# A change to a kernel

A Trainium2 kernel in Tile. Each change is traced through the code before it is run; then its result is given, and at the end why.

## The inputs

From the reference program:

~~~python
D_MODEL = 1024
BATCH = 1
SEQ = 2048
DEPTH = 1
HEAD_DIM = 64
D_MIX = D_MODEL
RG_WIDTH = 3 * D_MIX // 8
HG_WIDTH = 3 * D_MIX // 8
SC_WIDTH = D_MIX - RG_WIDTH - HG_WIDTH
RG_HEADS = RG_WIDTH // HEAD_DIM
HG_HEADS = HG_WIDTH // HEAD_DIM
RG_CONV = 4
SC_CONV = 3
FFN_CONV = 3
RG_C = 8.0
HG_CHUNK = 64
D_FF = 2816
PLE_DIM = 256
EPS = 1e-6
PROJ_SIZES = [RG_WIDTH, RG_WIDTH,
              HG_WIDTH, HG_WIDTH, HG_WIDTH, HG_WIDTH,
              SC_WIDTH, SC_WIDTH, SC_WIDTH]
N_PROJ = sum(PROJ_SIZES)
PROJ_SPLITS = [int(s) for s in np.cumsum(PROJ_SIZES)[:-1]]
kernel_name = 'hymba_style_rglru_hgrn2_shortconv_hybrid'
_drawn_inputs = setup_inputs
def setup_inputs(seed: int = 0) -> dict:
    key = jax.random.key(seed)
    ks = jax.random.split(key, 24)
    n = jax.random.normal
    f32 = jnp.float32
    u = jax.random.uniform(ks[10], (DEPTH, RG_WIDTH), f32, 0.9, 0.999)
    a0 = u ** (1.0 / RG_C)
    rg_lambda = jnp.log(a0) - jnp.log1p(-a0)
    return {
        'x': n(ks[0], (BATCH, SEQ, D_MODEL), f32),
        'p': n(ks[1], (DEPTH, BATCH, SEQ, PLE_DIM), f32),
        'norm_mix_gain': 1.0 + 0.02 * n(ks[2], (DEPTH, D_MODEL), f32),
        'w_in': n(ks[3], (DEPTH, D_MODEL, N_PROJ), f32) * D_MODEL ** -0.5,
        'rg_conv_w': n(ks[4], (DEPTH, RG_CONV, RG_WIDTH), f32) * RG_CONV ** -0.5,
        'rg_conv_b': 0.01 * n(ks[5], (DEPTH, RG_WIDTH), f32),
        'rg_w_r': n(ks[6], (DEPTH, RG_HEADS, HEAD_DIM, HEAD_DIM), f32) * HEAD_DIM ** -0.5,
        'rg_b_r': 0.01 * n(ks[7], (DEPTH, RG_HEADS, HEAD_DIM), f32),
        'rg_w_i': n(ks[8], (DEPTH, RG_HEADS, HEAD_DIM, HEAD_DIM), f32) * HEAD_DIM ** -0.5,
        'rg_b_i': 0.01 * n(ks[9], (DEPTH, RG_HEADS, HEAD_DIM), f32),
        'rg_lambda': rg_lambda,
        'hg_lower_bounds': 0.1 * n(ks[11], (DEPTH, HG_WIDTH), f32),
        'sc_conv_w': n(ks[12], (DEPTH, SC_CONV, SC_WIDTH), f32) * SC_CONV ** -0.5,
        'mix_out_gain': 1.0 + 0.02 * n(ks[13], (DEPTH, D_MIX), f32),
        'w_out': n(ks[14], (DEPTH, D_MIX, D_MODEL), f32) * D_MIX ** -0.5,
        'norm_ffn_gain': 1.0 + 0.02 * n(ks[15], (DEPTH, D_MODEL), f32),
        'ffn_w_up': n(ks[16], (DEPTH, D_MODEL, 2 * D_FF), f32) * D_MODEL ** -0.5,
        'ffn_conv_w': n(ks[17], (DEPTH, FFN_CONV, 2 * D_FF), f32) * FFN_CONV ** -0.5,
        'ffn_w_down': n(ks[18], (DEPTH, D_FF, D_MODEL), f32) * D_FF ** -0.5,
        'ple_w_proj': n(ks[19], (DEPTH, PLE_DIM, D_MODEL), f32) * PLE_DIM ** -0.5,
        'ple_w_gate': n(ks[20], (DEPTH, D_MODEL, D_MODEL), f32) * D_MODEL ** -0.5,
        'final_norm_gain': 1.0 + 0.02 * n(ks[21], (D_MODEL,), f32),
    }
def setup_inputs(seed=0):
    import zlib
    import numpy as np
    out = dict(_drawn_inputs(seed))
    spreads = {}
    factors = {'rg_b_r': 23.712,
     'rg_b_i': 8.0,
     'mix_out_gain': 4.031,
     'norm_ffn_gain': 5.063,
     'final_norm_gain': 7.536}
    for name, (base, spread) in spreads.items():
        noise = np.random.default_rng([zlib.crc32(name.encode()), seed]).standard_normal(out[name].shape)
        drawn = base * np.exp(spread * noise) if base else spread * noise
        out[name] = __import__('jax').numpy.asarray(drawn.astype(out[name].dtype))
    for name, factor in factors.items():
        out[name] = (out[name] * factor).astype(out[name].dtype)
    return out
~~~

## The kernel

This version passes the check below.

~~~python
from contextlib import ExitStack
import numpy as np
import concourse.bass as bass
import concourse.tile as tile
from concourse import mybir
from concourse._compat import with_exitstack
F32 = mybir.dt.float32
F32R = mybir.dt.float32r
I32 = mybir.dt.int32
AF = mybir.ActivationFunctionType
ALU = mybir.AluOpType
AX = mybir.AxisListType
P = 128
SEQ = 2048
NH = 2
TH = SEQ // NH
CH = 512
NC = TH // CH
D = 1024
KD = D // P
DFF = 2816
NJ = DFF // P
PLE = 256
NP = PLE // P
EPS = 1e-6
C = 64
NL = 6
KQ = KD // 2
VCOLS = [("g1", 8), ("g2", 8), ("g3", 8), ("gm", 8), ("rcw", 12), ("rcb", 3), ("rbr", 3), ("rbi", 3),
         ("lam", 3), ("hlb", 3), ("scw", 6), ("fcw", 132)]
VOFF = {}
NV = 0
for _n, _w in VCOLS:
    VOFF[_n] = NV
    NV += _w
KIDENT, KONES, KBLK = 0, 128, 129
NK = 257
@with_exitstack
def trunk(ctx, tc, xT, pT, w_in, w_out, w_up, w_down, w_pp, w_pg, wr_bd, wi_bd, vecs, consts, masks, out):
    nc = tc.nc
    cp = ctx.enter_context(tc.tile_pool(name="cp", bufs=1))
    wp = ctx.enter_context(tc.tile_pool(name="wp", bufs=3))
    bp = ctx.enter_context(tc.tile_pool(name="bp", bufs=40))
    dp = ctx.enter_context(tc.tile_pool(name="dp", bufs=1, space=bass.MemoryType.DRAM))
    sp = ctx.enter_context(tc.tile_pool(name="sp", bufs=4))
    mm = ctx.enter_context(tc.tile_pool(name="mm", bufs=2, space=bass.MemoryType.PSUM))
    sm = ctx.enter_context(tc.tile_pool(name="sm", bufs=4, space=bass.MemoryType.PSUM))
    ACT = nc.scalar.activation
    TT = nc.vector.tensor_tensor
    TS = nc.vector.tensor_scalar
    STT = nc.vector.scalar_tensor_tensor
    MUL, ADD, SUB = ALU.mult, ALU.add, ALU.subtract
    MM = nc.tensor.matmul
    uid = [0]
    last_split = [None, None]
    def nm(s):
        uid[0] += 1
        return f"{s}_{uid[0]}"
    def t4(name="t4", dt=F32):
        return bp.tile([P, TH], dt, tag="b", name=nm(name))
    def split_chunk(src, name, eng=None):
        t = t4(name, F32R)
        split(t[:, :CH], t[:, CH:], src, eng)
        return t
    def t2(name="t2"):
        return sp.tile([P, CH], F32, tag="t2", name=nm(name))
    def ps2(name="ps2"):
        return mm.tile([P, TH], F32, tag="mm", name=nm(name))
    def ps1(n=CH, name="ps1"):
        return sm.tile([P, n], F32, tag="sm", name=nm(name))
    def cks(c):
        return slice(c * CH, (c + 1) * CH)
    pools = {}
    def ftile(name, dt=F32):
        return pools["ff"].tile([P, TH], dt, tag="ff", name=nm(name))
    GROUPS = [[j, j + 1] for j in range(0, NJ - 2, 2)] + [[NJ - 2], [NJ - 1]]
    def ple_chunks(last):
        return [(0, CH), (CH, CH // 2), (CH + CH // 2, CH // 2)] if last else [(0, CH), (CH, CH)]
    def kc(w):
        return w.rearrange("p k c -> p (k c)")
    def raw_w(src):
        raw = wp.tile([P, D], F32, tag="wr", name=nm("wr"))
        dst = raw if len(src.shape) == 2 else raw.rearrange("p (a b) -> p a b", b=src.shape[2])
        nc.sync.dma_start(dst, src)
        return raw
    def whole(src, tile_of):
        raw = raw_w(src)
        hi, lo = tile_of("wh", F32R), tile_of("wl", F32R)
        split(hi, lo, raw)
        return hi, lo
    raws = {}
    QS = [slice(0, CH), slice(CH, D)]
    def raw_pair(ab):
        raw = wp.tile([P, D], F32, tag="wr", name=nm("wr"))
        for sl, src in zip(QS, ab):
            nc.sync.dma_start(raw[:, sl], src)
        return raw
    def quarter(j, i, k):
        return kc(w_up[i * NJ + j])[:, QS[k]]
    def raw_q(src):
        raw = pools["ff"].tile([P, CH], F32, tag="q", name=nm("q"), bufs=3)
        dst = raw if len(src.shape) == 2 else raw.rearrange("p (a b) -> p a b", b=src.shape[2])
        nc.sync.dma_start(dst, src)
        return raw
    def one(src):
        t = t4("wt", F32R)
        split(t[:, :CH], t[:, CH:], src)
        return t
    def sums(*key):
        raws[key] = pools["ff"].tile([P, D], F32, tag="s", name=nm("s"), bufs=1)
        return raws[key]
    def up_jobs(hf, j):
        a, b, s = (hf, j, 0), (hf, j, 1), (hf, j, 2)
        def load0():
            raws[a] = raw_pair((quarter(j, 0, 0), quarter(j, 1, 0)))
        def load1():
            raws[b] = raw_pair((quarter(j, 1, 1), quarter(j, 0, 1)))
        def s1():
            t = sums(*s)
            TT(t[:, QS[0]], raws[a][:, QS[1]], raws[b][:, QS[0]], op=ADD)
            TT(t[:, QS[1]], t[:, QS[0]], raws[a][:, QS[0]], op=SUB)
            return one(t[:, QS[0]])
        def s4():
            t = raws[s]
            TT(t[:, QS[0]], raws[b][:, QS[1]], t[:, QS[1]], op=SUB)
            return one(t[:, QS[0]])
        def s3():
            t = raws[s]
            TT(t[:, QS[1]], raws[a][:, QS[0]], raws[a][:, QS[1]], op=SUB)
            return one(t[:, QS[1]])
        if j == 0:
            return [(("f", hf, 0), load0, lambda: one(raws[a][:, QS[0]])),
                    (("f", hf, 1), None, lambda: one(raws[a][:, QS[1]])),
                    (("f", hf, 2), load1, lambda: one(raws[b][:, QS[1]])),
                    (("f", hf, 3), None, lambda: one(raws[b][:, QS[0]]))]
        return [((1, hf, j), load0, lambda: one(raws[a][:, QS[0]])),
                ((5, hf, j), load1, s1),
                ((6, hf, j), None, lambda: one(raws[s][:, QS[1]])),
                ((2, hf, j), None, lambda: one(raws[b][:, QS[1]])),
                ((3, hf, j), None, s4),
                ((7, hf, j), None, s3)]
    def last_job(hf, j):
        def load():
            raws[hf, j, 3] = raw_q(quarter(j, 1, 1))
        return (4, hf, j), load, lambda: one(raws[hf, j, 3])
    def down_jobs(hf, gi):
        js = GROUPS[gi]
        per = 4 // len(js)
        jobs = []
        for i in range(KD // per):
            def load(i=i):
                src = w_down[i * per : (i + 1) * per, :, js[0] : js[-1] + 1, :].rearrange("m p j c -> p m (j c)")
                raws[hf, gi, "d", i] = raw_q(src)
            jobs.append((("d", hf, gi, i), load, lambda i=i: one(raws[hf, gi, "d", i])))
        return jobs
    IN_UNITS = [9, 6, 12, 15, 10, 7, 13, 16, 11, 8, 14, 0, 3, 1, 4, 2, 5, 20, 22, 18, 21, 23, 19, 17]
    wlist = []
    for hf in range(NH):
        wlist += [(("in", hf, m), lambda m=m: whole(kc(w_in[m]), t4)) for m in IN_UNITS]
        wlist += [(("out", hf, c, m), lambda m=m: whole(kc(w_out[m]), t4)) for c in range(NC) for m in range(KD)]
        for j in range(NJ):
            jobs = up_jobs(hf, j)
            if j > 1:
                jobs.insert(2, last_job(hf, j - 1))
            wlist += jobs
            if j % 2 == 0 and j:
                wlist += down_jobs(hf, j // 2 - 1)
        wlist.append(last_job(hf, NJ - 1))
        for gi in range(len(GROUPS) - 2, len(GROUPS)):
            wlist += down_jobs(hf, gi)
        wlist += [(("pg", hf, t, m), lambda m=m: whole(kc(w_pg[m]), t4)) for t in range(len(ple_chunks(hf == NH - 1))) for m in range(KD)]
    wlist = [job if len(job) == 3 else (job[0], None, job[1]) for job in wlist]
    wat = {job[0]: i for i, job in enumerate(wlist)}
    wmade = {}
    wpos = [0, 0]
    def w_upto(n):
        while wpos[1] < min(n, len(wlist)):
            key, _, make = wlist[wpos[1]]
            while wpos[0] <= wpos[1]:
                load = wlist[wpos[0]][1]
                wpos[0] += 1
                if load:
                    load()
            wpos[1] += 1
            wmade[key] = make()
    def w_get(*key, ahead=2, loads=0):
        n = wat[key] + 1 + ahead
        w_upto(n)
        while wpos[0] < min(n + loads, len(wlist)):
            load = wlist[wpos[0]][1]
            wpos[0] += 1
            if load:
                load()
        return wmade.pop(key)
    def w_mlp(*key):
        return w_get(*key, ahead=3, loads=3)
    def split(hi, lo, src, eng=None):
        i = ACT(hi, src, AF.Copy)
        last_split[:] = i, (eng or nc.vector).tensor_tensor(lo, src, hi.bitcast(F32), op=SUB)
    def wsl(w, k):
        return w[0][:, k * P : (k + 1) * P], w[1][:, k * P : (k + 1) * P]
    def mm3(ps, wk, rk, start, stop, **kw):
        MM(ps, wk[0], rk[0], start=start, stop=False, **kw)
        MM(ps, wk[0], rk[1], start=False, stop=False, **kw)
        MM(ps, wk[1], rk[0], start=False, stop=stop, **kw)
    def hsl(t):
        return t[:, :CH], t[:, CH:]
    def proj_gen(ps, w, hs, order=None, k0=0, k1=KD):
        order = order or list(range(KD))
        for i in range(k0, k1):
            k = order[i]
            mm3(ps, wsl(w, k), hsl(hs[k]), i == 0, i == len(order) - 1)
            yield
    def run(g):
        for _ in g:
            pass
    kt = cp.tile([P, KBLK], F32, name="kt")
    ident = kt[:, KIDENT : KIDENT + P]
    onecol = kt[:, KONES : KONES + 1]
    blk = cp.tile([P, P], F32R, name="blk")
    ones = cp.tile([P, P], F32R, name="ones")
    vt = cp.tile([P, NV], F32, name="vt")
    def vec(name, i):
        o = VOFF[name] + i
        return vt[:, o : o + 1]
    epsc = cp.tile([P, 1], F32, name="epsc")
    class Norm:
        def __init__(self):
            self.acc = None
        def add(self, src, eng=None, big=False):
            n = src.shape[-1]
            sq = (t4("sq") if big else t2("sq"))[:, :n]
            ACT(sq, src, AF.Square)
            if self.acc is not None:
                (eng or nc.vector).tensor_tensor(self.acc, self.acc, sq, op=ADD)
            else:
                self.acc = sq
        def rstd(self):
            n = self.acc.shape[-1]
            t = t4("sqs", F32R)
            split(t[:, :n], t[:, CH : CH + n], self.acc)
            pm = ps1(n, "pm")
            MM(pm, ones, t[:, :n], start=True, stop=False)
            MM(pm, ones, t[:, CH : CH + n], start=False, stop=True)
            ACT(self.acc, pm, AF.Ln, bias=epsc)
            ACT(self.acc, self.acc, AF.Exp, scale=-0.5)
        def bcast(self):
            return self.acc
    def head_norm(y, gain, scale=1.0):
        sq = [t2("sqh") for _ in range(NC)]
        parts = []
        for c in range(NC):
            ACT(sq[c], y[:, cks(c)], AF.Square, scale=scale)
            parts.append(split_chunk(sq[c], "sqp"))
        yield
        yield
        for c in range(NC):
            pm = head_sum(parts[c], "pmh")
            ACT(sq[c], pm, AF.Ln, bias=epsc)
        for c in range(NC):
            ACT(sq[c], sq[c], AF.Exp, scale=-0.5)
            STT(y[:, cks(c)], y[:, cks(c)], gain, sq[c], op0=MUL, op1=MUL)
    def head_sum(parts, name):
        ps = ps1(name=name)
        MM(ps, blk, parts[:, :CH], start=True, stop=False)
        MM(ps, blk, parts[:, CH:], start=False, stop=True)
        return ps
    ms = cp.tile([P, 64], F32, name="ms")
    nc.vector.memset(ms, 0.0)
    lam = vt[:, VOFF["lam"] : VOFF["lam"] + 3]
    c_neg, c_y, c_s, c_s2, c_p, nc8, pc8 = (ms[:, 3 * i : 3 * i + 3] for i in range(7))
    lbw, lbs, hlb, hom = (ms[:, 24 + 3 * i : 27 + 3 * i] for i in range(4))
    g8 = ms[:, 40:43]
    def derived():
        TS(c_neg, lam, -1.0, None, op0=MUL)
        TT(c_y, lam, c_neg, op=ALU.min)
        ACT(c_y, c_y, AF.Exp)
        hl = vt[:, VOFF["hlb"] : VOFF["hlb"] + 3]
        TT(lbw, hl, hl, op=SUB)
        ACT(lbw, lbw, AF.Exp)
        nc.vector.reciprocal(lbs, lbw)
        TT(lbw, lbw, lbs, op=MUL)
        TT(hlb, lbw, lbw, op=SUB)
        TS(hom, hlb, -1.0, 1.0, op0=MUL, op1=ADD)
        TS(c_s, c_y, 2.0, None, op0=ADD)
        nc.vector.reciprocal(c_s2, c_s)
        TT(c_s, c_y, c_s2, op=MUL)
        TT(c_s2, c_s, c_s, op=MUL)
        nc.vector.memset(c_p, 1.0 / 17)
        for i in (15, 13, 11, 9, 7, 5, 3, 1):
            TT(c_p, c_p, c_s2, op=MUL)
            TS(c_p, c_p, 1.0 / i, None, op0=ADD)
        TT(c_p, c_p, c_s, op=MUL)
        TS(c_neg, c_neg, 0.0, None, op0=ALU.max)
        STT(c_p, c_p, 2.0, c_neg, op0=MUL, op1=ADD)
        TS(pc8, c_p, 8.0, None, op0=MUL)
        TS(nc8, c_p, -8.0, None, op0=MUL)
        TS(g8, vt[:, VOFF["gm"] + 3 : VOFF["gm"] + 6], 0.125, None, op0=MUL)
    utail = cp.tile([P, 3, 3], F32, name="utail")
    ctail = cp.tile([P, 2, 2], F32, name="ctail")
    ftail = cp.tile([P, 2 * NJ, 2], F32, name="ftail")
    hcar = cp.tile([P, 3], F32, name="hcar")
    scar = cp.tile([P, 3, C], F32, name="scar")
    def conv(dst, src, taps, bias, tail, first, last):
        n = len(taps)
        if bias is None:
            ACT(dst, src, AF.Copy, scale=taps[0])
        else:
            ACT(dst, src, AF.Identity, scale=taps[0], bias=bias)
        for d in range(1, n):
            STT(dst[:, d:TH], src[:, 0 : TH - d], taps[d], dst[:, d:TH], op0=MUL, op1=ADD)
            if not first:
                STT(dst[:, 0:d], tail[:, n - 1 - d : n - 1], taps[d], dst[:, 0:d], op0=MUL, op1=ADD)
        if not last:
            nc.vector.tensor_copy(tail, src[:, TH - n + 1 : TH])
    def h_apply(dst, xs, gain, pr, pool=()):
        for k in range(KD):
            s = t2("hx")
            STT(s, xs[k], vec(gain, k), pr, op0=MUL, op1=MUL)
            dst[k] = split_chunk(s, "h", nc.gpsimd if k in pool else None)
            yield
    def stats_stream(hf, c):
        n = Norm()
        for k in range(KD):
            s = t2("xs")
            nc.gpsimd.dma_start(s, xT[k, :, hf * TH + c * CH : hf * TH + (c + 1) * CH])
            n.add(s)
        n.rstd()
        return n
    nc.vector.memset(epsc, EPS)
    warm = cp.tile([P, 1], F32, name="warm")
    ACT(warm, epsc, AF.Square)
    t = t2("ones")[:, :P]
    nc.vector.memset(t, 1.0 / D)
    ACT(ones, t, AF.Copy)
    h = [[None] * KD for _ in range(NC)]
    x0 = [[], []]
    def x_load(xs, hf, c, eng):
        t0 = hf * TH + c * CH
        for k in range(0, KD, 2):
            t = t4("xl")
            eng.dma_start(t.rearrange("p (k t) -> p k t", k=2), xT[k : k + 2, :, t0 : t0 + CH].rearrange("k p t -> p k t"))
            xs += [t[:, :CH], t[:, CH:]]
    x_load(x0[0], 0, 0, nc.sync)
    nc.sync.dma_start(kt, consts[:, :KBLK])
    w_upto(1)
    nc.sync.dma_start(vt, vecs)
    w_upto(2)
    x_load(x0[1], 0, 1, nc.sync)
    norms = [Norm(), Norm()]
    for k in range(KD):
        norms[0].add(x0[0][k])
    norms[0].rstd()
    pr = norms[0].bcast()
    for k in range(KD):
        norms[1].add(x0[1][k], nc.gpsimd, True)
    run(h_apply(h[0], x0[0], "g1", pr))
    nc.vector.memset(hcar, 0.0)
    nc.vector.memset(scar, 0.0)
    for hf in range(NH):
        first, last = hf == 0, hf == NH - 1
        T0 = hf * TH
        mx = tc.alloc_tile_pool(name=f"mx{hf}", bufs=1)
        accs, qzs = [], []
        for i in range(NC):
            t = mx.tile([P, 8, P], F32, name=nm("acc"))
            nc.gpsimd.memset(t, 0.0)
            accs.append(t)
        for i in range(2):
            t = mx.tile([P, 8, 2, C], F32, name=nm("qz"))
            nc.gpsimd.memset(t, 0.0)
            qzs.append(t)
        y = [None] * KD
        z = {}
        rgw = mx.tile([P, 2, 2, 3, P], F32R, name=nm("rgw"))
        mk = mx.tile([P, NL - 1, C], I32, name=nm("mk"))
        def mixer_consts():
            nc.scalar.dma_start(mk, masks)
            for i, src in enumerate((wr_bd, wi_bd)):
                t = t4("rgw")[:, : 3 * P].rearrange("p (a b) -> p a b", b=P)
                nc.scalar.dma_start(t, src)
                split(rgw[:, i, 0], rgw[:, i, 1], t)
        def hg_f(j, ps):
            f, K = t4("f"), t4("K")
            ACT(f, ps, AF.Sigmoid)
            TS(f, f, hom[:, j : j + 1], hlb[:, j : j + 1], op0=MUL, op1=ADD)
            TS(K, f, -1.0, 1.0, op0=MUL, op1=ADD)
            T = t4("T")
            tl = [f]
            o = 0
            for l in range(NL):
                n = TH >> (l + 1)
                src = tl[-1].rearrange("p (n two) -> p n two", two=2)
                dst = T[:, o : o + n]
                TT(dst, src[:, :, 0], src[:, :, 1], op=MUL)
                tl.append(dst)
                o += n
            z["K", j], z["T", j] = K, tl
        def hg_q(j, ps):
            Q, dv = t4("Q"), t4("dv")
            ACT(Q, ps, AF.Silu)
            K, f = z["K", j], z["T", j][0]
            TT(dv, Q, K, op=MUL)
            TT(Q, Q, f, op=MUL)
            parts = [split_chunk(dv[:, cks(c)], "dp") for c in range(NC)]
            Kv, Qv, Fv = (t.rearrange("p (n two) -> p n two", two=2) for t in (K, Q, f))
            e = t2("l0")
            TT(e, Qv[:, :, 1], Kv[:, :, 0], op=MUL)
            parts.append(split_chunk(e, "lp"))
            TT(Qv[:, :, 1], Qv[:, :, 1], Fv[:, :, 0], op=MUL)
            TT(Kv[:, :, 0], Kv[:, :, 0], Fv[:, :, 1], op=MUL)
            z["Q", j], z["dv", j], z["dp", j] = Q, dv, parts
        def hg_v(j, ps):
            v = t4("v")
            ACT(v, ps, AF.Copy)
            z["v", j] = v
        def hg_g(j, ps):
            sg = t4("sg")
            ACT(sg, ps, AF.Silu)
            z["sg", j] = sg
            if y[3 + j] is not None:
                TT(y[3 + j], y[3 + j], sg, op=MUL)
        def rg_u(j, ps):
            u = t4("u")
            conv(u, ps, [vec("rcw", j * 4 + 3 - d) for d in range(4)], vec("rcb", j), utail[:, j, :], first, last)
            z["u", j] = u
            z["up", j] = [split_chunk(u[:, cks(c)], "up") for c in range(NC)]
        def rg_g(j, ps):
            g = t4("ge")
            ACT(g, ps, AF.Gelu_apprx_tanh)
            z["ge", j] = g
        def sc_c(j, ps):
            cc = t4("cc")
            ACT(cc, ps, AF.Copy)
            z["cc", j] = cc
        def sc_v(j, ps):
            cc, yt = z["cc", j], t4("ysc")
            TT(cc, cc, ps, op=MUL)
            conv(yt, cc, [vec("scw", j * 3 + 2 - d) for d in range(3)], None, ctail[:, j, :], first, last)
            z["y", j] = yt
        def sc_b(j, ps):
            TT(z["y", j], z["y", j], ps, op=MUL)
        EVAC = [(9, hg_f), (6, hg_q), (12, hg_v), (15, hg_g), (0, rg_u), (3, rg_g), (20, sc_c), (22, sc_v), (18, sc_b)]
        def evac(m, ps):
            for b0, fn in EVAC:
                if b0 <= m < b0 + (3 if b0 < 18 else 2):
                    fn(m - b0, ps)
        done = [0]
        def gemm():
            ws, pss = [w_get("in", hf, m) for m in IN_UNITS[:2]], [ps2("pz"), ps2("pz")]
            for c in range(NC):
                for i in range(2):
                    yield from proj_gen(pss[i][:, cks(c)], ws[i], h[c])
                    if c == NC - 1:
                        evac(IN_UNITS[i], pss[i])
                        done[0] += 1
            for m in IN_UNITS[2:]:
                w, ps = w_get("in", hf, m), ps2("pz")
                for c in range(NC):
                    yield from proj_gen(ps[:, cks(c)], w, h[c])
                evac(m, ps)
                done[0] += 1
        G = gemm()
        def fill(n):
            for _ in range(n):
                if next(G, 1) == 1:
                    return
        def fill_to(units):
            while done[0] < units and next(G, 1) is None:
                pass
        def weave(chain, units, steps):
            quanta = (units - done[0]) * NC * KD
            i = 0
            for _ in chain:
                i += 1
                fill(max(0, round(quanta * i / steps) - round(quanta * (i - 1) / steps)))
            fill_to(units)
        def hg_chain(j):
            K, Q, dv, v, tl = (z[n, j] for n in ("K", "Q", "dv", "v", "T"))
            parts = z["dp", j]
            Vv, Dv = (t.rearrange("p (n two) -> p n two", two=2) for t in (v, dv))
            e = t2("l0")
            for c in range(NC):
                pd = head_sum(parts[c], "pd")
                STT(dv[:, cks(c)], v[:, cks(c)], 64.0, pd, op0=MUL, op1=MUL)
            pd = head_sum(parts[NC], "pd")
            STT(e, Vv[:, :, 0], 64.0, pd, op0=MUL, op1=MUL)
            TT(Dv[:, :, 1], Dv[:, :, 1], e, op=ADD)
            for l in range(1, NL):
                hb = 1 << l
                n = TH // (2 * hb)
                qz = qzs[l % 2]
                Kv = K.rearrange("p (n two h) -> p n two h", two=2, h=hb)
                Qv = Q.rearrange("p (n two h) -> p n two h", two=2, h=hb)
                Tv = tl[l].rearrange("p (n two) -> p n two", two=2)
                for hd in range(2):
                    rows = slice(hd * C, (hd + 1) * C)
                    ACT(qz[rows, :, hd, :].rearrange("p a (n h) -> p a n h", h=hb),
                        Q[rows, :].rearrange("p (a n two h) -> p a n two h", a=8, two=2, h=hb)[:, :, :, 1, :], AF.Copy)
                TT(Qv[:, :, 1, :], Qv[:, :, 1, :], Tv[:, :, 0:1].to_broadcast([P, n, hb]), op=MUL)
                yield
                pls = []
                for c in range(NC):
                    pl = ps1(name="pl")
                    for t in range(4):
                        tk = c * CH + t * P
                        MM(pl[:, t * P : (t + 1) * P], K[:, tk : tk + P], qz[:, c * 4 + t].rearrange("p a b -> p (a b)"),
                           start=True, stop=True)
                    pls.append(pl)
                TT(Kv[:, :, 0, :], Kv[:, :, 0, :], Tv[:, :, 1:2].to_broadcast([P, n, hb]), op=MUL)
                for c in range(NC):
                    av = accs[c].rearrange("p a (n two h) -> p a n two h", two=2, h=hb)[:, :, :, 1, :]
                    mv = mk[:, l - 1, :].rearrange("p (n h) -> p n h", h=hb)[:, None, :, :].to_broadcast([P, 8, C // hb, hb])
                    nc.vector.copy_predicated(av, mv, pls[c].rearrange("p (a n h) -> p a n h", a=8, h=hb))
            yield
            prevS = scar[:, j, :]
            for c in range(NC):
                vT, kT = t2("vT"), t2("kT")
                for src, dst in ((v, vT), (K, kT)):
                    pt = ps1(name="pt")
                    for t in range(4):
                        tk = c * CH + t * P
                        nc.tensor.transpose(pt[:, t * P : (t + 1) * P], src[:, tk : tk + P], ident)
                    ACT(dst, pt, AF.Copy)
                yield
                pu = [ps1(4 * C, "pu"), ps1(4 * C, "pu")]
                for n in range(8):
                    t, rows = n // 2, slice((n % 2) * C, (n % 2) * C + C)
                    for hd in range(2):
                        cols = slice(t * P + hd * C, t * P + (hd + 1) * C)
                        MM(pu[n % 2][hd * C : (hd + 1) * C, t * C : (t + 1) * C], kT[rows, cols], vT[rows, cols],
                           start=True, stop=True)
                S = mx.tile([P, 8, C], F32, tag="S", name=nm("S"), bufs=2)
                Sin = []
                for n in range(8):
                    Sin.append(prevS)
                    STT(S[:, n, :], prevS, tl[NL][:, c * 8 + n : c * 8 + n + 1],
                        pu[n % 2][:, (n // 2) * C : (n // 2 + 1) * C], op0=MUL, op1=ADD)
                    prevS = S[:, n, :]
                pi = ps1(name="pi")
                for t in range(4):
                    for hd in range(2):
                        MM(pi[hd * C : (hd + 1) * C, t * P : (t + 1) * P], vT[:, t * P + hd * C : t * P + (hd + 1) * C],
                           accs[c][:, t * 2 + hd, :], start=True, stop=True)
                TT(dv[:, cks(c)], dv[:, cks(c)], pi, op=ADD)
                yield
                po = ps1(name="po")
                for n in range(8):
                    for hd in range(2):
                        rows = slice(hd * C, (hd + 1) * C)
                        MM(po[rows, n * C : (n + 1) * C], Sin[n][rows, :],
                           Q[rows, c * CH + n * C : c * CH + (n + 1) * C], start=True, stop=True)
                TT(dv[:, cks(c)], dv[:, cks(c)], po, op=ADD)
            if not last:
                nc.vector.tensor_copy(scar[:, j, :], prevS)
            yield from head_norm(dv, g8[:, j : j + 1], 0.125)
            if ("sg", j) in z:
                TT(dv, dv, z["sg", j], op=MUL)
            y[3 + j] = dv
        def rg_chain(j):
            u = z["u", j]
            parts = z["up", j]
            gates = [t4("r"), t4("ig")]
            for c in range(NC):
                for gi, bname in ((0, "rbr"), (1, "rbi")):
                    pg = ps1(name="pg")
                    mm3(pg, (rgw[:, gi, 0, j], rgw[:, gi, 1, j]), hsl(parts[c]), True, True)
                    ACT(gates[gi][:, cks(c)], pg, AF.Sigmoid, bias=vec(bname, j))
            r, ig = gates
            a = t4("a")
            ACT(a, r, AF.Exp, scale=nc8[:, j : j + 1])
            ACT(r, r, AF.Tanh, scale=pc8[:, j : j + 1])
            TT(u, u, ig, op=MUL)
            yield
            ACT(ig, a, AF.Square)
            STT(r, ig, 1.0, r, op0=ADD, op1=MUL)
            ACT(r, r, AF.Sqrt)
            TT(u, u, r, op=MUL)
            nc.vector.tensor_tensor_scan(u, a, u, 0.0 if first else hcar[:, j : j + 1], op0=MUL, op1=ADD)
            if not last:
                nc.vector.tensor_copy(hcar[:, j : j + 1], u[:, TH - 1 : TH])
            TT(u, u, z["ge", j], op=MUL)
            yield
            yield from head_norm(u, vec("gm", j))
            y[j] = u
        def sc_chain(j):
            yield
            yield from head_norm(z["y", j], vec("gm", 6 + j))
            y[6 + j] = z["y", j]
        order = [3, 4, 0, 1, 2, 6, 7, 5]
        ys = [[None] * KD for _ in range(NC)]
        def ysplit(k):
            for c in range(NC):
                ys[c][k] = split_chunk(y[k][:, cks(c)], "ys")
        if first:
            fill(6)
            norms[1].rstd()
            fill(5)
            run(h_apply(h[1], x0[1], "g1", norms[1].bcast(), (1, 3, 5)))
            with tc.issue_after(last_split[0].ins), tc.issue_after(last_split[1].ins):
                derived()
            t = t4("blk")[:, :P]
            nc.scalar.dma_start(t, consts[:, KBLK:])
            ACT(blk, t, AF.Copy)
        mixer_consts()
        fill_to(4)
        weave(hg_chain(0), 8, 13)
        weave(hg_chain(1), 11, 13)
        weave(hg_chain(2), 15, 13)
        weave(rg_chain(0), 17, 4)
        weave(rg_chain(1), 19, 4)
        weave(rg_chain(2), 21, 4)
        weave(sc_chain(0), 23, 3)
        for k in order[:6]:
            ysplit(k)
        weave(sc_chain(1), 24, 3)
        ysplit(7)
        mx.release()
        pools["ff"] = ff = tc.alloc_tile_pool(name=f"ff{hf}", bufs=6)
        x = [None] * KD
        xd = [dp.tile([P, TH], F32, name=nm("xd")) for _ in range(KD)]
        def out_evac(c, m, ps, n):
            xr = t2("xr")
            nc.gpsimd.dma_start(xr, xT[m, :, T0 + c * CH : T0 + (c + 1) * CH])
            if c == 0:
                x[m] = t4("x")
            TT(x[m][:, cks(c)], xr, ps, op=ADD)
            n.add(x[m][:, cks(c)])
            if c == NC - 1:
                nc.gpsimd.dma_start(xd[m], x[m])
        X = {i: [None] * KQ for i in range(1, 8)}
        h0, h1 = [], []
        def hx(dst, k, c, pr):
            STT(dst, x[k][:, cks(c)], vec("g2", k), pr, op0=MUL, op1=MUL)
        def h2_first(pr):
            for i in range(KQ):
                t = t4("h0")
                h0.extend([t[:, :CH], t[:, CH:]])
            for k in range(KD):
                hx(h0[k], k, 0, pr)
                X[1 if k < KQ else 2][k % KQ] = split_chunk(h0[k], "h")
                yield
        def h2_second(pr):
            for i in range(KQ):
                t = t4("h1")
                h1.extend([t[:, :CH], t[:, CH:]])
            for q in range(KQ):
                hx(h1[q], q, 1, pr)
                TT(h0[q], h1[q], h0[q], op=SUB)
                X[5][q] = split_chunk(h0[q], "h")
            yield
            for q in range(KQ):
                hx(h1[KQ + q], KQ + q, 1, pr)
                X[3][q] = split_chunk(h1[KQ + q], "h")
            yield
            for q in range(KQ):
                TT(h0[q], h1[KQ + q], h0[q], op=SUB)
                nc.gpsimd.tensor_tensor(h1[q], h1[KQ + q], h1[q], op=SUB)
                X[6][q] = split_chunk(h0[q], "h")
            yield
            for q in range(KQ):
                nc.gpsimd.tensor_tensor(h0[KQ + q], h0[KQ + q], h0[q], op=SUB)
                X[7][q] = split_chunk(h1[q], "h")
            yield
            for q in range(KQ):
                X[4][q] = split_chunk(h0[KQ + q], "h")
        norms = [Norm(), Norm()]
        happ = iter(())
        for c in range(NC):
            for m0 in range(0, KD, 2):
                ps = ps2("po2")
                pr2 = [ps[:, cks(0)], ps[:, cks(1)]]
                if c == 0 and m0 == 0:
                    ws = [w_get("out", hf, c, m) for m in range(2)]
                    for i in range(2):
                        run(proj_gen(pr2[i], ws[i], ys[c], order, 0, 6))
                    for i in range(2):
                        run(proj_gen(pr2[i], ws[i], ys[c], order, 6, 7))
                    ysplit(5)
                    for i in range(2):
                        run(proj_gen(pr2[i], ws[i], ys[c], order, 7, 8))
                        out_evac(c, m0 + i, pr2[i], norms[c])
                else:
                    for i in range(2):
                        g = proj_gen(pr2[i], w_get("out", hf, c, m0 + i), ys[c], order)
                        for q, _ in enumerate(g):
                            if q % 4 == 1:
                                next(happ, None)
                        out_evac(c, m0 + i, pr2[i], norms[c])
                        if c == 1 and m0 == 0:
                            if i == 0:
                                norms[0].rstd()
                            else:
                                happ = h2_first(norms[0].bcast())
        run(happ)
        acts = {}
        def prod(ps, w, xs_, start, stop):
            for q in range(KQ):
                mm3(ps, wsl(hsl(w), q), hsl(xs_[q]), start and q == 0, stop and q == KQ - 1, skip_group_check=True)
        C0, C1 = cks(0), cks(1)
        def conv_gu(m, zt):
            t = ftile("gu")
            conv(t, zt, [vec("fcw", m * 3 + 2 - d) for d in range(3)], None, ftail[:, m, :], first, last)
            return t
        zs, post = {}, {}
        def g_conv(j):
            zs[j, "g"] = conv_gu(j, zs[j, 0])
        def g_silu(j):
            g = zs[j, "g"]
            ACT(g, g, AF.Silu)
        def u_conv(j):
            zs[j, "u"] = conv_gu(NJ + j, zs[j, 1])
        def gu_mul(j):
            g = zs[j, "g"]
            TT(g, g, zs[j, "u"], op=MUL)
        def gu_split(j):
            hi, lo = t4("ahi", F32R), t4("alo", F32R)
            split(hi, lo, zs[j, "g"])
            acts[j] = (hi, lo)
        def up_first():
            w0, w1 = w_get("f", hf, 0), w_get("f", hf, 1)
            A, A2, BC = ps1(name="pa"), ps1(name="pa"), ps2("pbc")
            zg, zu = ftile("zg"), ftile("zu")
            prod(A, w0, X[1], True, False)
            ACT(zg[:, C1], A, AF.Copy)
            norms[1].rstd()
            prod(A2, w1, X[1], True, False)
            ACT(zu[:, C1], A2, AF.Copy)
            h2 = h2_second(norms[1].bcast())
            next(h2)
            w2 = w_get("f", hf, 2, ahead=1)
            prod(A, w2, X[2], False, True)
            ACT(zg[:, C0], A, AF.Copy)
            next(h2)
            w3 = w_get("f", hf, 3, ahead=0)
            prod(A2, w3, X[2], False, True)
            ACT(zu[:, C0], A2, AF.Copy)
            prod(BC[:, C0], w0, X[5], True, False)
            prod(BC[:, C1], w1, X[5], True, False)
            next(h2)
            prod(BC[:, C0], w2, X[3], False, True)
            TT(zg[:, C1], zg[:, C1], BC[:, C0], op=ADD)
            prod(BC[:, C1], w3, X[3], False, True)
            TT(zu[:, C1], zu[:, C1], BC[:, C1], op=ADD)
            zs[0, 0], zs[0, 1] = zg, zu
            g_conv(0)
            run(h2)
        banks = {}
        def last_prod(j):
            A, zu = banks.pop(j), zs[j, 1]
            prod(A, w_mlp(4, hf, j), X[4], False, True)
            ACT(zu[:, C0], A, AF.Copy)
        def up(j):
            A, B = ps1(name="pa"), ps1(name="pb")
            banks[j] = A
            zg, zu = zs[j, 0], zs[j, 1] = ftile("zg"), ftile("zu")
            prod(A, w_mlp(1, hf, j), X[1], True, False)
            ACT(zg[:, C0], A, AF.Copy)
            if j % 2 == 0 or j == 1:
                g_silu(j - 1)
            prod(B, w_mlp(5, hf, j), X[5], True, False)
            ACT(zu[:, C1], B, AF.Copy)
            if j > 1:
                last_prod(j - 1)
            u_conv(j - 1)
            prod(A, w_mlp(6, hf, j), X[6], False, False)
            ACT(zg[:, C1], A, AF.Copy)
            gu_mul(j - 1)
            Cc = ps1(name="pc")
            prod(Cc, w_mlp(2, hf, j), X[2], True, True)
            TT(zg[:, C0], zg[:, C0], Cc, op=ADD)
            gu_split(j - 1)
            prod(B, w_mlp(3, hf, j), X[3], False, True)
            TT(zg[:, C1], zg[:, C1], B, op=ADD)
            prod(A, w_mlp(7, hf, j), X[7], False, False)
            TT(zu[:, C1], zu[:, C1], A, op=ADD)
            g_conv(j)
        xs = [[None] * KD for _ in range(NC)]
        def xsplit(c, k):
            xs[c][k] = split_chunk(x[k][:, cks(c)], "xs")
        def down_pair(gi, todo):
            js = GROUPS[gi]
            for m in range(KD):
                if m % 2 == 0:
                    w = w_mlp("d", hf, gi, m // 2)
                ps = ps2("pdn")
                for c in range(NC):
                    for i, j in enumerate(js):
                        mm3(ps[:, cks(c)], wsl(hsl(w), m % 2 * 2 + i), [a[:, cks(c)] for a in acts[j]], i == 0, i == 1)
                st = t4("st")
                ACT(st, ps, AF.Copy)
                nc.gpsimd.dma_start(xd[m], st, accum_op=ADD)
                if m == 0:
                    todo()
        def down_last(gi, todo=None):
            j = GROUPS[gi][0]
            w = [w_mlp("d", hf, gi, i) for i in range(2)]
            for c in range(NC):
                for m in range(KD):
                    ps = ps1(name="pdn")
                    mm3(ps, wsl(hsl(w[m // 4]), m % 4), [a[:, cks(c)] for a in acts[j]], True, True)
                    TT(x[m][:, cks(c)], x[m][:, cks(c)], ps, op=ADD)
                    if gi == len(GROUPS) - 1:
                        xsplit(c, m)
                    if todo and c == 0 and m == 5:
                        todo()
        def stats_steps():
            for c in range(NC):
                n = Norm()
                for k in range(KD):
                    s = t2("xs")
                    nc.sync.dma_start(s, xT[k, :, T0 + TH + c * CH : T0 + TH + (c + 1) * CH])
                    n.add(s)
                    yield
                n.rstd()
                nstats.append(n)
        up_first()
        nstats = []
        stats = iter(()) if last else stats_steps()
        for j in range(1, NJ):
            up(j)
            if j > 1:
                next(stats, None)
            if j % 2 == 0:
                down_pair(j // 2 - 1, lambda: g_silu(j))
        run(stats)
        for m in range(KD):
            x[m] = t4("x")
            nc.gpsimd.dma_start(x[m], xd[m])
        j = NJ - 1
        g_silu(j)
        last_prod(j)
        u_conv(j)
        gu_mul(j)
        down_last(len(GROUPS) - 2, lambda: gu_split(j))
        down_last(len(GROUPS) - 1)
        ff.release()
        pl = tc.alloc_tile_pool(name=f"pl{hf}", bufs=1)
        pws = []
        for i in range(2):
            raw = wp.tile([P, D], F32, tag="wr", name=nm("wr"))
            hi, lo = (pl.tile([P, D], F32R, name=nm("pw")) for _ in range(2))
            nc.sync.dma_start(raw.rearrange("p (m a) -> p m a", m=4), w_pp[4 * i : 4 * i + 4].rearrange("m p k c -> p m (k c)"))
            split(hi, lo, raw)
            pws.append((hi, lo))
        def finish(sl, n, big):
            pr = n.bcast()
            w = sl.stop - sl.start
            for m in range(KD):
                s = (t4("o") if big else pl.tile([P, CH], F32, tag="o", name=nm("o"), bufs=2))[:, :w]
                STT(s, x[m][:, sl], vec("g3", m), pr, op0=MUL, op1=MUL)
                nc.sync.dma_start(out[m, :, T0 + sl.start : T0 + sl.stop], s)
                yield
        hn = [[None] * KD for _ in range(NC)]
        todo = iter(())
        before = None
        chunks = ple_chunks(last)
        for ci, (t0, n) in enumerate(chunks):
            c, o = t0 // CH, t0 % CH
            sl = slice(t0, t0 + n)
            raw, phi, plo = t4("pr"), t4("ph", F32R), t4("pl", F32R)
            nc.sync.dma_start(raw[:, : NP * n].rearrange("p (k t) -> p k t", k=NP),
                              pT[:, :, T0 + t0 : T0 + t0 + n].rearrange("k p t -> p k t"))
            split(phi[:, : NP * n], plo[:, : NP * n], raw[:, : NP * n])
            if ci == 1 and not last:
                xn = [[], []]
                for i in range(NC):
                    x_load(xn[i], hf + 1, i, nc.gpsimd)
                h0 = h_apply(hn[0], xn[0], "g1", nstats[0].bcast(), (1, 3, 5, 7))
            norm = Norm()
            for m in range(KD):
                pp = ps1(n, name="pp")
                for k in range(NP):
                    wk = [a[:, ((m % 4) * NP + k) * P : ((m % 4) * NP + k + 1) * P] for a in pws[m // 4]]
                    mm3(pp, wk, (phi[:, k * n : (k + 1) * n], plo[:, k * n : (k + 1) * n]), k == 0, k == NP - 1)
                ps = ps2("pgt")[:, :n]
                w = w_get("pg", hf, ci, m)
                for k in range(KD):
                    t = xs[c][k]
                    mm3(ps, wsl(w, k), (t[:, o : o + n], t[:, CH + o : CH + o + n]), k == 0, k == KD - 1)
                    if k % 4 == 1:
                        next(todo, None)
                g = t2("g")[:, :n]
                ACT(g, ps, AF.Sigmoid)
                TT(g, g, pp, op=MUL)
                TT(x[m][:, sl], x[m][:, sl], g, op=ADD)
                norm.add(x[m][:, sl])
                if ci and m == (1 if n < CH else 0):
                    before[1].rstd()
                if ci and m == (3 if n < CH else 1):
                    run(todo)
                    todo = finish(*before, last and ci > 1)
                    if not last:
                        todo = zip(todo, h0)
            before = (sl, norm)
        run(todo)
        if not last:
            run(h_apply(hn[1], xn[1], "g1", nstats[1].bcast(), (1, 3, 5, 7)))
        before[1].rstd()
        run(finish(*before, last))
        pl.release()
        h = hn
def _tiles(w, nk):
    k, m = w.shape
    return np.ascontiguousarray(w.reshape(nk, P, m // P, P).transpose(2, 1, 0, 3))
def _cols(v):
    return v.reshape(-1, P).T
def _consts():
    k = np.zeros((P, NK), np.float32)
    k[:, KIDENT : KIDENT + P] = np.eye(P)
    k[:, KONES] = 1.0
    for i in range(2):
        k[i * 64 : i * 64 + 64, KBLK + i * 64 : KBLK + i * 64 + 64] = 1.0 / 64
    s = np.arange(P)[:, None]
    mk = np.zeros((P, NL - 1, C), np.int32)
    for l in range(1, NL):
        hb = 1 << l
        i = np.arange(C)[None, :]
        t = (i // hb) * 2 * hb + hb + i % hb
        mk[:, l - 1, :] = (s // (2 * hb) == t // (2 * hb)) & (s % (2 * hb) < hb)
    return k, mk
def kernel(**inputs):
    import concourse.bacc as _bacc
    from concourse.bass_utils import run_bass_kernel_spmd as _run
    a = {k: np.asarray(v) for k, v in inputs.items()}
    def blockdiag(w):
        o = np.zeros((P, 3, P), np.float32)
        for i in range(6):
            r = (i % 2) * 64
            o[r : r + 64, i // 2, r : r + 64] = w[0, i]
        return o
    def taps(w):
        n, c = w.shape
        return w.reshape(n, c // P, P).transpose(2, 1, 0).reshape(P, -1)
    parts = {
        "g1": _cols(a["norm_mix_gain"][0]), "g2": _cols(a["norm_ffn_gain"][0]), "g3": _cols(a["final_norm_gain"]),
        "gm": _cols(a["mix_out_gain"][0]), "rcw": taps(a["rg_conv_w"][0]), "rcb": _cols(a["rg_conv_b"][0]),
        "rbr": _cols(a["rg_b_r"][0].reshape(-1)), "rbi": _cols(a["rg_b_i"][0].reshape(-1)),
        "lam": _cols(a["rg_lambda"][0]), "hlb": _cols(a["hg_lower_bounds"][0]), "scw": taps(a["sc_conv_w"][0]),
        "fcw": taps(a["ffn_conv_w"][0]),
    }
    consts, masks = _consts()
    arrs = [
        ("xT", np.ascontiguousarray(a["x"][0].T).reshape(KD, P, SEQ)),
        ("pT", np.ascontiguousarray(a["p"][0, 0].T).reshape(NP, P, SEQ)),
        ("w_in", _tiles(a["w_in"][0], KD)),
        ("w_out", _tiles(a["w_out"][0], KD)),
        ("w_up", _tiles(a["ffn_w_up"][0], KD)),
        ("w_down", _tiles(a["ffn_w_down"][0], NJ)),
        ("w_pp", _tiles(a["ple_w_proj"][0], NP)),
        ("w_pg", _tiles(a["ple_w_gate"][0], KD)),
        ("wr_bd", blockdiag(a["rg_w_r"])),
        ("wi_bd", blockdiag(a["rg_w_i"])),
        ("vecs", np.ascontiguousarray(np.concatenate([parts[n] for n, _ in VCOLS], 1))),
        ("consts", consts),
        ("masks", masks),
    ]
    nc = _bacc.Bacc("TRN2", target_bir_lowering=False, num_devices=1, dynamic_dma_scratch_size=1024)
    arrays, args = {}, []
    for n, v in arrs:
        arrays["in_" + n] = v
        args.append(nc.dram_tensor("in_" + n, v.shape, mybir.dt.from_np(v.dtype), kind="ExternalInput").ap())
    args.append(nc.dram_tensor("out_y", (KD, P, SEQ), F32, kind="ExternalOutput").ap())
    with tile.TileContext(nc) as tc:
        trunk(tc, *args)
    r = _run(nc, [arrays], core_ids=[0])
    o = r.results[0]["out_y"]
    return np.ascontiguousarray(o.reshape(D, SEQ).T).reshape(1, SEQ, D)
~~~

## The check

Each version is built for the chip and then run in the instruction-level simulator with its race detector on. The run must end, and the outputs must be finite and agree with the reference within bounds. A version can fail by a data race, a semaphore race, a deadlock, NaN or inf, wrong values, a read of memory that it has not written, or a refusal by the build. The simulator fills memory that was never written with NaN and refuses most reads of bytes that still belong to an earlier tile. Tile gives a tile its slot at its first write; tiles of one tag take their slots in the order in which the code first writes them, while other ready work may be reordered; a deadlock over slots is found when the kernel is built.

## Change 1, to the kernel above

~~~diff
--- before.py
+++ after.py
@@ -42,7 +42,7 @@
     wp = ctx.enter_context(tc.tile_pool(name="wp", bufs=3))
     bp = ctx.enter_context(tc.tile_pool(name="bp", bufs=40))
     dp = ctx.enter_context(tc.tile_pool(name="dp", bufs=1, space=bass.MemoryType.DRAM))
-    sp = ctx.enter_context(tc.tile_pool(name="sp", bufs=4))
+    sp = ctx.enter_context(tc.tile_pool(name="sp", bufs=3))
     mm = ctx.enter_context(tc.tile_pool(name="mm", bufs=2, space=bass.MemoryType.PSUM))
     sm = ctx.enter_context(tc.tile_pool(name="sm", bufs=4, space=bass.MemoryType.PSUM))
     ACT = nc.scalar.activation
@@ -98,7 +98,7 @@
     def quarter(j, i, k):
         return kc(w_up[i * NJ + j])[:, QS[k]]
     def raw_q(src):
-        raw = pools["ff"].tile([P, CH], F32, tag="q", name=nm("q"), bufs=3)
+        raw = pools["ff"].tile([P, CH], F32, tag="q", name=nm("q"), bufs=2)
         dst = raw if len(src.shape) == 2 else raw.rearrange("p (a b) -> p a b", b=src.shape[2])
         nc.sync.dma_start(dst, src)
         return raw
@@ -224,12 +224,16 @@
         o = VOFF[name] + i
         return vt[:, o : o + 1]
     epsc = cp.tile([P, 1], F32, name="epsc")
+    lnc = cp.tile([P, 1], F32, name="lnc")
     class Norm:
         def __init__(self):
             self.acc = None
         def add(self, src, eng=None, big=False):
             n = src.shape[-1]
-            sq = (t4("sq") if big else t2("sq"))[:, :n]
+            if self.acc is None:
+                sq = sp.tile([P, CH], F32, tag="acc", name=nm("acc"), bufs=4)[:, :n]
+            else:
+                sq = (t4("sq") if big else t2("sq"))[:, :n]
             ACT(sq, src, AF.Square)
             if self.acc is not None:
                 (eng or nc.vector).tensor_tensor(self.acc, self.acc, sq, op=ADD)
@@ -243,7 +247,11 @@
             MM(pm, ones, t[:, :n], start=True, stop=False)
             MM(pm, ones, t[:, CH : CH + n], start=False, stop=True)
             ACT(self.acc, pm, AF.Ln, bias=epsc)
-            ACT(self.acc, self.acc, AF.Exp, scale=-0.5)
+            ACT(self.acc, self.acc, AF.Exp, scale=-0.5, bias=lnc)
+            u = t4("nr")[:, :n]
+            ACT(u, self.acc, AF.Square)
+            STT(u, pm, EPS, u, op0=ADD, op1=MUL)
+            STT(self.acc, u, 1.5 * 2.0 ** (1 / 3), self.acc, op0=SUB, op1=MUL)
         def bcast(self):
             return self.acc
     def head_norm(y, gain, scale=1.0):
@@ -328,6 +336,7 @@
         n.rstd()
         return n
     nc.vector.memset(epsc, EPS)
+    nc.vector.memset(lnc, -np.log(2.0) / 3)
     warm = cp.tile([P, 1], F32, name="warm")
     ACT(warm, epsc, AF.Square)
     t = t2("ones")[:, :P]
@@ -345,6 +354,7 @@
     nc.sync.dma_start(kt, consts[:, :KBLK])
     w_upto(1)
     nc.sync.dma_start(vt, vecs)
+    TS(vt[:, VOFF["g1"] : VOFF["gm"]], vt[:, VOFF["g1"] : VOFF["gm"]], -1.0, None, op0=MUL)
     w_upto(2)
     x_load(x0[1], 0, 1, nc.sync)
     norms = [Norm(), Norm()]
~~~

### Trace

1. Hunks in order.
 - `sp` default `bufs` goes from 4 to 3, which touches tag `t2` ([P, 512] F32, 2048 B per partition each).
 - `raw_q` goes from 3 to 2 slots of tag `q` in the `ff` pool.
 - A new `lnc` [P, 1] appears in `cp`.
 - The first square of each `Norm` goes to a new tag `acc` in `sp`, 4 slots, instead of `t2` or a `b` tile.
 - `rstd` gets a biased Exp, a `b` tile `nr`, a Square and two STTs, the first reading `pm`.
 - `lnc` is set by memset to -ln2/3.
 - `vt` columns g1 to g3 are negated in place after the load.

2. Algebra of `rstd`. With v = pm + EPS, Exp gives y = a·v^-0.5, where a = 2^(-1/3). Square then `STT(u, pm, EPS, u, op0=ADD, op1=MUL)` gives u = a²·w, where w is about 1. The last STT computes (u − 1.5·2^(1/3))·y = v^-0.5·(a³w − 1.5) = v^-0.5·(0.5w − 1.5). At w = 1 this is −v^-0.5, a Newton step with its sign flipped. Values: a² = 0.630, 1.5·2^(1/3) = 1.890, difference −1.260, times 0.794 gives −1.000. The magnitude is right and the sign is negative.

3. Does every consumer meet a negated gain? `VOFF["g1"]` = 0 and `VOFF["gm"]` = 24, so the TS covers g1, g2 and g3 exactly. The uses of `bcast()` are `h_apply` with "g1" (startup, nstats[0], nstats[1]), `hx` with "g2" and `finish` with "g3". `head_norm` has its own Exp, without `lnc`, and uses gm, which stays positive; `g8` also reads gm. Each minus meets exactly one minus, and the TS runs once, outside the `hf` loop. The sign closes.

4. Operands. `pm` is PSUM and `u` SBUF, so the first STT has one PSUM tensor input, within the PSUM page's limit of one for VectorE in the Trainium skill. Its output is in SBUF. The final STT overwrites its own second input element for element, at the same address. `lnc` is written by `nc.vector.memset(lnc, ...)` before the first `rstd`. `vt` is written by DMA before the TS in code, and Tile carries that dependency. ACT and VectorE both read `pm`, but the STT needs `u`, which needs the Square after Ln, so the two reads are chained. The step closes.

5. `nr` in tag `b` with 40 slots: can it lack a slot? `sqs` precedes it in the same tag with no `b` tile between. `sqs` is last read by the two matmuls into `pm`, and `nr` is first written after Ln and Exp of `pm`. The slot that `sqs` leaves is therefore free by then, even if all others are held. `pm` is held slightly longer in `sm`. In `up_first`, A, pm and A2 are the sm tiles around it, three of four, and `pm` ends without needing A2. No cycle.

6. Tag `acc`, 4 slots. Startup holds norms[0] and norms[1], both used up by `h_apply`. The out phase holds two, the second consumed in `h2_second` during `up_first`. `stats_steps` then holds two until the PLE phase. PLE of hf 0 has two chunks, so the peak is nstats[0], nstats[1], chunk 0, chunk 1: four live in four slots. For hf 1 there are no nstats and three chunks at most, so at most three live. The first write in `add` is the Square into the fresh tile; later squares still go to `t2` or `b`. Gpsimd adds on the `acc` tile touch SBUF only. The count fits exactly.

7. Tag `t2` with 3 slots. `head_norm` keeps two `sqh` across two yields. In `hg_chain`, `vT` and `kT` stay across yields, plus one `l0` of `hg_q` running in the fill, consumed at once: three. For c = 1, `vT` takes the third slot and `kT` waits for the c = 0 pair, last read by `pu` and `pi` matmuls earlier in code. By the time `head_norm` writes its pair, `vT` and `kT` of c = 1 have only earlier readers. In the out phase `xr` and `sq` are transient, as are `xs` with `sq` in stats, and `g`, `sq`, `hx` in PLE. The removed accumulators were the long holders. No wait on later code.

8. Tag `q` with 2 slots is the tight place. `w_mlp` uses `loads=3`, so after a call three jobs may be loaded but not made. The four down jobs of a group are consecutive, so three `raw_q` loads can precede the first one's consumer in code. Example: d0, d1, d2 loaded; d2's DMA waits for `one(raws[..., 0])`, which comes later in code.
 Is that a cycle? The consumer of d0 needs d0's DMA and a `b` tile. Earlier `b` tiles come from up work, stats or d-independent jobs, none of which reads d2. The `wr` loads issued after d2 use another tag, and up work needs them but not d2. The later q loads queue behind d2 in tag order only.

9. Could the sync queue make it one? `stats_steps` also issues `nc.sync.dma_start(s, xT[...])`, and its Square on ACT stands before d0's split in code. With a queue fixed to code order, d2's wait would hold `xs`, `xs` the Square, and the Square d0's split. Tile orders first writes of one tag; other ready work may be reordered, so the `xs` DMA may go ahead of the blocked d2, and the split becomes ready. In the true dependency graph no edge leads from d0's split back to d2. It stays the riskiest point, with lost overlap the likely cost. At the tail, last_job, then d, d, d, d give the same pattern.

10. Space, in bytes per partition.
 - `cp`: kt 544, blk 512, ones 512, vt 800, epsc, lnc, warm and hcar 128, ms 256, utail 64, ctail 32, ftail 352, scar 768, total 3968.
 - `wp` 12288; `bp` 163840; `sp` 6144 + 8192 = 14336. Base 194432.
 - `ff`: 24576 + q 4096 + s 4096 = 32768. Sum 227200.
 - `mx`: 8192 + 8192 + 6144 + 1280 + 4096 = 27904, sum 222336.
 - `pl`: 20480, sum 214912.
 The trn2 partition is 229376 B (Trainium skill, SBUF page). The kernel sets `dynamic_dma_scratch_size=1024`; subtracting that leaves 228352. The peak of 227200 fits with 1152 B over, if the builder takes nothing further.

11. Weighing. Values and sign agree in steps 2 and 3, operands are legal, and `acc` and `t2` counts close. What remains is the q lookahead beyond its slots, closed because d0's consumer `one(raws[hf, gi, "d", i])` does not depend on d2, and the narrow space total. The forecast is a pass, with deadlock on `q` the first alternative.

Verdict before the run: it passes the check (chance of passing: 75 in 100).

### Result

The version passed the check. It also gave the right result on a Trainium2 chip.

## Why change 1 passed

A near version deadlocked:

~~~text
DeadlockException: Deadlock detected!
Tile wr_1475_9393 (needed by I-9394, InstDMACopy from kernel.py::84) is waiting for a slot of tag 'wr' of pool 'wp' (bufs=3); all of that tag's slots are held by wr_1436_9210, wr_1449_9271, wr_1462_9332.
Tile nr_1413_9090 (needed by I-9093, InstActivation from kernel.py::250) is waiting for a slot of tag 't2' of pool 'sp' (bufs=4); all of that tag's slots are held by sq_1343_8701, sq_1410_9082, sq_605_4021, sq_880_5832.
Tile pgt_1435_9209 (needed by I-9216, InstMatmult from kernel.py::203) is waiting for a slot of tag 'mm' of pool 'mm' (bufs=2); all of that tag's slots are held by pgt_1415_9103, pgt_1422_9148.
[cut]
~~~

From that version to this one:

~~~diff
--- before.py
+++ after.py
@@ -43,5 +43,5 @@
     bp = ctx.enter_context(tc.tile_pool(name="bp", bufs=40))
     dp = ctx.enter_context(tc.tile_pool(name="dp", bufs=1, space=bass.MemoryType.DRAM))
-    sp = ctx.enter_context(tc.tile_pool(name="sp", bufs=4))
+    sp = ctx.enter_context(tc.tile_pool(name="sp", bufs=3))
     mm = ctx.enter_context(tc.tile_pool(name="mm", bufs=2, space=bass.MemoryType.PSUM))
     sm = ctx.enter_context(tc.tile_pool(name="sm", bufs=4, space=bass.MemoryType.PSUM))
@@ -99,5 +99,5 @@
         return kc(w_up[i * NJ + j])[:, QS[k]]
     def raw_q(src):
-        raw = pools["ff"].tile([P, CH], F32, tag="q", name=nm("q"), bufs=3)
+        raw = pools["ff"].tile([P, CH], F32, tag="q", name=nm("q"), bufs=2)
         dst = raw if len(src.shape) == 2 else raw.rearrange("p (a b) -> p a b", b=src.shape[2])
         nc.sync.dma_start(dst, src)
@@ -231,5 +231,8 @@
         def add(self, src, eng=None, big=False):
             n = src.shape[-1]
-            sq = (t4("sq") if big else t2("sq"))[:, :n]
+            if self.acc is None:
+                sq = sp.tile([P, CH], F32, tag="acc", name=nm("acc"), bufs=4)[:, :n]
+            else:
+                sq = (t4("sq") if big else t2("sq"))[:, :n]
             ACT(sq, src, AF.Square)
             if self.acc is not None:
@@ -244,8 +247,7 @@
             MM(pm, ones, t[:, :n], start=True, stop=False)
             MM(pm, ones, t[:, CH : CH + n], start=False, stop=True)
-            v = t2("nr")[:, :n]
             ACT(self.acc, pm, AF.Ln, bias=epsc)
             ACT(self.acc, self.acc, AF.Exp, scale=-0.5, bias=lnc)
-            u = v
+            u = t4("nr")[:, :n]
             ACT(u, self.acc, AF.Square)
             STT(u, pm, EPS, u, op0=ADD, op1=MUL)
~~~

The tight place is `before[1].rstd()` in the second `ple_chunks` pass of the first half. Four accumulators are live there: `nstats[0]`, `nstats[1]`, the previous chunk's and the new chunk's.

In the near version all four sat in tag `t2`, and the message lists them as the holders: `sq_605_4021`, `sq_880_5832`, `sq_1343_8701`, `sq_1410_9082`. There `v = t2("nr")[:, :n]` needed a fifth slot of four. `sq_1343_8701` is freed only after `finish` has read it, `finish` needs `rstd`, and `rstd` needs `nr_1413_9090`. The `mm` and `wr` waits likely follow, since `g` is also `t2`.

The kernel before the change held the same four in `t2`, but its `rstd` took no `t2` slot. The STTs of `finish` write tag `o`, so they could run ahead and free a slot.

Here `tag="acc"` with `bufs=4` holds exactly those four, leaving the three `t2` slots to short-lived tiles. `u = t4("nr")[:, :n]` draws from `b`, where `sqs`, the tile just before it, is released by the two matmuls into `pm`.

The rule, from the message and the code: a tile must not wait for a slot whose release depends on that tile.

The trace in hindsight. The forecast was right. Step 6 decided it, counting "four live in four slots", and step 5 closed `nr` through the slot of `sqs`; together they remove the printed cycle. One step is false: step 9's chain through the sync queue does not exist in this code. Counting `wlist` with `ahead=3, loads=3`, d2 is loaded at `w_mlp(6, hf, j)` and d0 is split at `w_mlp(2, hf, j)`, both inside `up(j)`, while `next(stats, None)` comes only after `up(j)`. No `xs` DMA therefore stands between d2's load and d0's split, and even a queue fixed to code order would not close that loop; step 9's conclusion, that no edge leads back from d0's split to d2, holds all the same. Recounted: `acc` peak 4 of 4; 3968 + 12288 + 163840 + 14336 = 194432, plus 32768 gives 227200, leaving 1152 below 228352. Step 10 rested on the builder taking nothing further. The pass settles that the total fits for this build, along with the exactly full `acc` tag; the chip run separately gave the right result.

To carry over. When a scratch tile is added to a routine that finishes a long-lived accumulator, count the accumulators live at each call in that tag, and check that the new tile's slot does not depend on the routine's own result.
